# A change to a kernel

A Trainium2 kernel in raw Bass. Each change is traced through the code before it is run; then its result is given, and at the end why.

## The inputs

From the reference program:

~~~python
D_MODEL = 1024
BATCH = 1
SEQ = 512
DEPTH = 1
MEM_LEN = 256
A_HEADS = 4
A_QK_DIM = 64
A_V_DIM = 2 * A_QK_DIM
B_HEADS = 4
B_HEAD_DIM = 64
DILATED_PATTERNS = ((128, 1), (512, 4), (2048, 16))
DILATED_BLK = 128
C_HEADS = 4
C_HEAD_DIM = 64
IDX_HEADS = 8
IDX_DIM = 64
TOPK_MAX = 256
IN_SPLITS = (
    A_HEADS * 2 * A_QK_DIM,
    A_HEADS * 2 * A_QK_DIM,
    A_HEADS * A_V_DIM,
    B_HEADS * B_HEAD_DIM,
    B_HEADS * B_HEAD_DIM,
    B_HEADS * B_HEAD_DIM,
    C_HEADS * C_HEAD_DIM,
    C_HEADS * C_HEAD_DIM,
    C_HEADS * C_HEAD_DIM,
    IDX_HEADS * IDX_DIM,
    IDX_DIM,
    IDX_HEADS,
)
N_IN = 3656
MIX_WIDTH = A_HEADS * A_V_DIM + B_HEADS * B_HEAD_DIM + C_HEADS * C_HEAD_DIM
REL_BUCKETS = 32
REL_MAX_DIST = 2048
N_BIAS_HEADS = A_HEADS + B_HEADS + C_HEADS
MEM_HEADS = 4
MEM_HEAD_DIM = D_MODEL // MEM_HEADS
D_FF = 2816
CONV_WIDTH = 3
Q_BLK = 128
EPS = 1e-6
NEG = -1e30
DEPTH_2 = 2
RMS_EPS = 1e-6
MACARON_WEIGHT = 0.5
N_ODD = DEPTH_2 // 2
def setup_inputs(seed=0):
    out = dict(first_inputs(seed))
    for name, value in second_inputs(seed + 1).items():
        if name != "x":
            out[name + "_2"] = value
    return out
def setup_inputs(seed=0):
    import zlib
    import numpy as np
    out = dict(_drawn_inputs(seed))
    spreads = {}
    factors = {'lam_q1': 8.0,
     'norm_mem': 3.576,
     'pool_scale_2': 3.64,
     'mla_q_norm_g_2': 8.0,
     'mla_kv_norm_g_2': 8.0}
    for name, (base, spread) in spreads.items():
        noise = np.random.default_rng([zlib.crc32(name.encode()), seed]).standard_normal(out[name].shape)
        drawn = base * np.exp(spread * noise) if base else spread * noise
        out[name] = __import__('jax').numpy.asarray(drawn.astype(out[name].dtype))
    for name, factor in factors.items():
        out[name] = (out[name] * factor).astype(out[name].dtype)
    return out
~~~

## The kernel

This version passes the check below. Parts that the changes do not touch are left out, as marked.

~~~python
import math
from contextlib import ExitStack
import numpy as np
import concourse.bass as bass
from concourse import mybir
F32 = mybir.dt.float32
F32R = mybir.dt.float32r
ALU = mybir.AluOpType
ACT = mybir.ActivationFunctionType
AX_X = mybir.AxisListType.X
P = 128
D = 1024
DC = D // P
T = 512
QT = T // P
M = 256
FF = 2816
FC = FF // P
EPS = 1e-6
NEG = -1e30
# ... lines 21 to 23 left out
TWO_PI = 2 * math.pi
TWO_PI_PARTS = (6.28125, 0.0019350051879882812, 3.0199159819567636e-07)
ROUND = 1.5 * 2.0 ** 23
SIN_MAX = 3.1415925
# ... lines 28 to 37 left out
for _name, _n in STREAM:
# ... lines 39 to 48 left out
for _name, _n in OUTPUTS:
    OUT_BASE[_name] = _o
    _o += _n
COLS = {}
_c = 0
for _name, _n in [
    ("norm_mix", 8), ("norm_mem", 8), ("norm_memkv", 8), ("norm_ffn", 8), ("norm_final", 8),
    ("norm_g", 48), ("final_norm_g", 8), ("subln", 1), ("q_norm", 2), ("kv_norm", 1), ("pool_scale", 4),
    ("conv_w", 3 * 2 * FC), ("conv_b", 2 * FC), ("hyena_w", 36), ("hyena_b", 12),
    ("filter_b", 3), ("filter_freq", 3), ("neg_time", 4), ("dft_weight", 1), ("nyquist", 4),
]:
# ... lines 60 to 67 stand in the diff
    return const if i is None else i * step + const
FILT_STEPS = 5
SPEC_DVE = 3 + FILT_STEPS * QT + 1
# ... lines 71 to 77 stand in the diff
class Order:
    def __init__(self, engine, sem):
        self.engine, self.sem, self.n, self.i, self.per = engine, sem, 0, None, 0
    def __call__(self, ins):
        ins.then_inc(self.sem, 1)
        self.n += 1
        self.engine.wait_ge(self.sem, value(self.i, self.per, self.n))
    def loop(self, i, per):
        self.i, self.per, self.begin = i, per, self.n
    def end(self, times):
        assert self.n - self.begin == self.per, (self.n - self.begin, self.per)
        self.n, self.i = self.begin + times * self.per, None
DUMP = []
def build_program(nc, A, out, upto=99):
    ctx = ExitStack()
    packs_total = {1: 32, 2: 40, 3: 72, 4: 140, 5: 208, 6: 232, 7: 368, 8: 388}.get(upto, PACKS)
    def sem(name):
        return ctx.enter_context(nc.semaphore(name))
    def region(start):
        place = {"at": start}
        def put(name, shape, dt=F32):
            n = 4
            for s in shape[1:]:
                n *= s
            n = (n + 31) // 32 * 32
            t = nc.alloc_sbuf_tensor_at(name, shape, dt, offset=place["at"])
            place["at"] += n
            return t
        return put, place
    start = (nc.sbuf_base + 63) // 64 * 64
    put, fixed = region(start)
# ... lines 109 to 113 left out
    ones = put("ones", [P, P])
    rstd = put("rstd", [P, T])
    sumsq = put("sumsq", [P, T])
    scratch_at = fixed["at"]
# ... lines 118 to 124 stand in the diff
    lin_lo = put("lin_lo", [P, DC, T], F32R)
    big_at = fixed["at"]
# ... lines 127 to 132 stand in the diff
    negmax = small[:, 12:16]
    expsum = small[:, 16:20]
    invsum = small[:, 20:24]
    idx_w = small[:, 24:56]
    top8 = small[:, 56:64]
    put, m1 = region(big_at)
# ... lines 139 to 144 left out
    put, m1l = region(lin_at)
# ... lines 146 to 152 left out
    put, m1d = region(big_at + 61440)
# ... lines 154 to 160 left out
    put, m2 = region(big_at)
# ... lines 162 to 173 left out
    put, m2l = region(lin_at)
    mprobs = put("mprobs", [P, 3, M])
    mprobs_t = put("mprobs_t", [P, 2, 2, T])
    put, m3 = region(big_at)
    act_hi = put("act_hi", [P, FC, T], F32R)
    act_lo = put("act_lo", [P, FC, T], F32R)
    m3f = m3["at"]
    gate = put("gate", [P, 2, T])
    up = put("up", [P, 2, T])
    hidden = put("hidden", [P, 2, T])
# ... lines 184 to 191 stand in the diff
    fsum_at = m4["at"]
    fsum = put("fsum", [P, QT, 2, T])
    fdiff = put("fdiff", [P, QT, 2, T])
    spec_at = m4["at"]
    spec_r = put("spec_r", [P, QT, 2, T])
    spec_s = put("spec_s", [P, QT, 2, T])
    spec_n = put("spec_n", [1, 2, T])
    inv_at = m4["at"]
# ... lines 200 to 210 stand in the diff
    pool_count = nc.alloc_sbuf_tensor_at("pool_count", [P, 4, T], F32, offset=inv_at)
    put, m4p = region(scratch_at)
    pool_in = put("pool_in", [P, 16 + T + 16])
# ... lines 214 to 221 stand in the diff
    filt = put("filt", [P, 4 * T])
    filt_sq = put("filt_sq", [P, 4 * T])
    assert m4s["at"] <= spec_at + 32768
    hy_wout = nc.alloc_sbuf_tensor_at("hy_wout", [64, 4 * T], F32, offset=inv_at)
    put, m4f = region(fsum_at)
# ... lines 227 to 231 left out
    put, m4l = region(lin_at)
# ... lines 233 to 237 left out
    put, m4o = region(spec_at)
    o4_hi = put("o4_hi", [P, DC, T], F32R)
    o4_lo = put("o4_lo", [P, DC, T], F32R)
    put, m5 = region(big_at)
# ... lines 242 to 253 left out
    put, m5l = region(lin_at)
    lprobs = put("lprobs", [P, 3, T])
    lprobs_t = put("lprobs_t", [P, 2, QT, T])
    ps = ctx.enter_context(nc.psum_tensor("ps", [P, 8, T], F32))
    STAT = 7
    bias_scratch = nc.dram_tensor("bias_scratch", (12, P, WIDTH), F32, kind="Internal").ap()
    raw_arrived = [sem("raw_even_arrived"), sem("raw_odd_arrived")]
    high_split = sem("high_split")
# ... lines 262 to 268 stand in the diff
    chunk_ready = sem("chunk_ready")
    squares_ready = sem("squares_ready")
    squares_summed = sem("squares_summed")
    stats_ready = sem("stats_ready")
    root_ready = sem("root_ready")
    renormed = sem("renormed")
# ... lines 275 to 282 left out
    hidden_low = sem("hidden_low")
# ... lines 284 to 311 left out
    mem_high = sem("mem_high")
# ... lines 313 to 318 stand in the diff
    hy_act = sem("hy_act")
# ... lines 320 to 358 left out
    SCORE_BANK = (0, 1, STAT)
    block = ctx.enter_context(nc.Block())
# ... lines 361 to 375 stand in the diff
                load(n, i)
        for n in range(packs_total, packs_total + AHEAD):
            load(n, None)
        if upto == 99:
            sp.wait_ge(stored, 16 * DC)
# ... lines 381 to 392 left out
    def _(pe):
# ... lines 394 to 397 left out
        def pack(phase, i, per_body, j, target, rhs, chunk0=0, chunks=8, total=8, ready=None):
# ... lines 399 to 401 left out
            for b in range(chunks):
# ... lines 403 to 409 left out
                mm = pe.matmul(target, wl, hi[:, k, :], start=False, stop=(k == total - 1))
            mm.then_inc(packs_used, 1)
        def stats(s):
# ... lines 413 to 419 stand in the diff
                pack(phase, None, 4, j, ps[:, j, 0:n], rhs, ready=ready if j == 0 else None)
                if j == 0 and s is not None:
                    stats(s)
            if outputs > 4:
                with pe.Fori(1, outputs // 4) as i:
                    for j in range(4):
                        wait_bank(phase, i, 4, j)
                        pack(phase, i, 4, j, ps[:, j, 0:n], rhs)
        def project_out(phase, rhs, ready, packs_each=1, total=8):
            with pe.Fori(0, 2) as i:
                for j in range(4):
                    wait_bank(phase, i, 4, j)
                    for c in range(packs_each):
                        pack(phase, i, 4 * packs_each, packs_each * j + c, ps[:, j, :], rhs, chunk0=8 * c,
                             chunks=min(8, total - 8 * c), total=total, ready=ready if j == 0 else None)
        def attend(A_, scores, turn_blocks, product, extra=None):
            for s in A_.steps(2):
                if s < A_.units:
                    scores(s)
                for u in A_.turned_at(s):
# ... lines 440 to 442 left out
                    source, blocks = turn_blocks(u)
# ... lines 444 to 566 left out
        attend(att2, memory_scores, lambda u: (mprobs[:, u % 3, :], 2), memory_product)
# ... lines 568 to 590 stand in the diff
                if t:
                    pe.wait_ge(hy_dve, 3 + FILT_STEPS * (t - 1) + c + 1)
                pe.matmul(ps[:, c, :], hid[:, t * P:(t + 1) * P], hy_wout[:, c * T:(c + 1) * T],
                          start=True, stop=True).then_inc(hy_pe, 1)
            pe.wait_ge(hy_act, 4 + 2 * (t + 1))
            for c in range(4):
                mm = pe.matmul(ps[:, 4 + c // 2, :], ones[:, :], filt_sq[:, c * T:(c + 1) * T],
                               start=(t == 0 and c % 2 == 0), stop=(t == QT - 1 and c % 2 == 1),
                               skip_group_check=True)
            mm.then_inc(hy_pe, 1)
        n = 0
        pe.wait_ge(hy_dve, 3 + FILT_STEPS * QT)
        for ft in range(QT):
            for part, (tab, src) in enumerate([(dcos, fsum), (dsin, fdiff)]):
                for o in range(2):
                    if n >= 4:
                        pe.wait_ge(hy_dve, SPEC_DVE + n - 3)
# ... lines 608 to 610 left out
                    mm.then_inc(hy_pe, 1)
                    n += 1
        for o in range(2):
            pe.wait_ge(hy_dve, SPEC_DVE + n - 3)
            for t in range(QT):
                mm = pe.matmul(ps[0:1, n % 4, :], col("nyquist", t), fsum[:, t, o, :], start=(t == 0), stop=(t == QT - 1))
# ... lines 617 to 623 stand in the diff
                if n == 0:
                    pe.wait_ge(hy_dve, PARTS_DVE)
                if n >= 2:
                    pe.wait_ge(hy_act, 13 + n - 1)
                for t in range(QT):
                    mm = pe.transpose(ps[:, 4 + n % 2, t * P:(t + 1) * P], src[:, c, t * P:(t + 1) * P], ident[:, :])
                mm.then_inc(hy_pe, 1)
                n += 1
        for o in range(2):
# ... lines 633 to 647 left out
            for t in range(QT):
# ... lines 649 to 657 left out
                if o == 0:
                    mm = pe.matmul(ps[:, 4 + t % 2, :], nyrow[0:1, cut], y_n[0:1, :], start=False, stop=True)
                else:
                    mm = pe.matmul(ps[:, 4 + t % 2, :], y_n[0:1, cut], nyrow[0:1, :], start=False, stop=True)
                mm.then_inc(hy_pe, 1)
        for g in range(4):
            pe.matmul(ps[:, g, :], poolw[:, g, :], pooled[:, g, :], start=True, stop=True).then_inc(hy_pe, 1)
        pe.wait_ge(out_ready, 16)
# ... lines 666 to 676 stand in the diff
        mm.then_inc(lat_sums, 1)
        pe.matmul(ps[:, 5, :], ones[:, :], scratch[:, 2, :], start=True, stop=True).then_inc(lat_sums, 1)
        pe.wait_ge(lat_ready, 3)
        pe.wait_ge(rope_ready, 1)
        pe.wait_ge(outs_done, OUT_BASE["mla_out"])
# ... lines 682 to 738 left out
        pe.wait_ge(att3.head_stored, MLA_HEADS)
# ... lines 740 to 747 stand in the diff
        order = Order(act, act_order)
        def split_high(n, i=None, per=4):
            act.wait_ge(raw_arrived[n % 2], value(i, 8 * per, 16 * (n // 2 + 1)))
            if i is not None or n >= 4:
# ... lines 752 to 758 left out
        def chunk(s, d, i, ready):
            c = 8 * s + d
            row = bass.ds(value(i, 4, d), 1)
            act.wait_ge(ready[0], value(i, 4, ready[1] + d + 1))
# ... lines 763 to 773 stand in the diff
            root(s)
            for j in range(1, 4):
                split_high(base + j)
            if packs > 4:
                with act.Fori(1, packs // 4) as i:
                    for j in range(4):
                        split_high(base + j, i)
        def residual(phase, s, packs_each=1):
            base = PACK_BASE[phase] + AHEAD
            with act.Fori(0, 2) as i:
                for j in range(4):
# ... lines 785 to 791 stand in the diff
                if first:
                    root(s)
                split_high(base + 2 * g + 1, i)
                f = value(i, 2, g)
                if conv:
                    for side in range(2):
                        act.wait_ge(outs_done, value(i, 4, outs + 2 * g + 1 + side))
                        if i is not None or g >= 2:
                            act.wait_ge(hidden_low, value(i, 2, n * FC + g - 1))
                        tile = value(i, 2, g + side * FC)
                        act.activation(conved[:, 2 * g + side, :], padded[:, side, 2:2 + T], ACT.Identity,
                                       scale=cols[:, bass.ds(tile + (COLS["conv_w"] + 2 * 2 * FC), 1)],
                                       bias=cols[:, bass.ds(tile + COLS["conv_b"], 1)]).then_inc(conv_begun, 1)
                    act.wait_ge(conv_gate, value(i, 2, g + 1))
                    g_buf, h_buf = conved[:, 2 * g, :], conved[:, 2 * g + 1, :]
                else:
                    act.wait_ge(outs_done, value(i, 4, outs + 2 * g + 1))
                    g_buf, h_buf = gate[:, g, :], hidden[:, g, :]
                act.activation(g_buf, g_buf, ACT.Silu).then_inc(gate_ready, 1)
                act.wait_ge(hidden_ready, value(i, 2, n * FC + g + 1))
                act.activation(act_hi[:, bass.ds(f, 1), :].rearrange("p a t -> p (a t)"), h_buf, ACT.Copy).then_inc(hidden_high, 1)
            up_step(None, 0, first=True)
            up_step(None, 1)
# ... lines 815 to 822 stand in the diff
        act.dma_start(maskrow[:, :], A["maskrow"]).then_inc(mixer_consts, 16)
        act.dma_start(diagmask[:, :], A["diagmask"]).then_inc(mixer_consts, 16)
        act.dma_start(lamrows[:, :, :], A["lam"].rearrange("(o a) b -> o a b", o=1).broadcast_to([P, 4, 64])).then_inc(mixer_consts, 16)
# ... lines 826 to 832 stand in the diff
        for v in range(8):
# ... lines 834 to 838 left out
        for qt in range(1, QT):
            for h in range(8):
# ... lines 841 to 843 left out
                act.activation(relu[:, n % 2, 0:(qt + 1) * P], ps[:, 4 + n % 2, 0:(qt + 1) * P], ACT.Relu,
                               scale=0.125).then_inc(idx_relu, 1)
# ... lines 846 to 931 left out
               lambda u: (mprobs_t[:, (u // 4) % 2, :, (u % 4) * P:(u % 4 + 1) * P], 2), memory_outs)
# ... lines 933 to 955 stand in the diff
        for t in range(QT):
            if t:
                act.wait_ge(hy_dve, 3 + FILT_STEPS * (t - 1) + 4)
            act.activation(decayed[:, :], absdecay[:, :], ACT.Exp, scale=col("neg_time", t)).then_inc(hy_act, 1)
            act.wait_ge(hy_dve, 3 + FILT_STEPS * t + 4)
            if t:
                act.wait_ge(hy_pe, 3 + 5 * t)
            act.activation(filt_sq[:, :], filt[:, :], ACT.Square).then_inc(hy_act, 1)
        act.wait_ge(hy_pe, 3 + 5 * QT)
        act.dma_start(bias_b[:, :, :], A["hy_bias"].rearrange("(o a) b -> o a b", o=1).broadcast_to([P, 2, T])).then_inc(hy_arrived, 16)
        act.activation(inv_norm[:, :, :], ps[:, 4:6, :], ACT.Sqrt).then_inc(hy_act, 1)
        act.wait_ge(hy_dve, SPEC_DVE + 18)
        act.dma_start(pool_count[:, :, :], A["pool_count"].rearrange("(o a) b -> o a b", o=1).broadcast_to([P, 4, T])).then_inc(hy_arrived, 16)
        base, outs = PACK_BASE["pool_hyena"] + AHEAD, OUT_BASE["pool_hyena"]
# ... lines 970 to 976 stand in the diff
                act.activation(parts[n // 4][:, n % 4, :], window[:, n % 2, 1:1 + T], ACT.Identity,
                               scale=col("hyena_w", 12 + n), bias=col("hyena_b", n)).then_inc(conv_mid, 1)
        n = 0
        for target in (gate0_t, z_t):
            for c in range(4):
                act.wait_ge(hy_pe, 3 + 5 * QT + 18 + n + 1)
                act.activation(target[:, :, c * P:(c + 1) * P], ps[:, 4 + n % 2, :].rearrange("p (t c) -> p t c", c=P),
                               ACT.Copy).then_inc(hy_act, 1)
                n += 1
        for k in range(DC):
# ... lines 987 to 1001 stand in the diff
            act.wait_ge(lat_sums, k + 1)
            act.activation(cq_root[:, k, :], ps[:, 4 + k, :], ACT.Sqrt, scale=1.0 / (256, 128)[k],
                           bias=eps_c).then_inc(lat_rooted, 1)
# ... lines 1005 to 1007 left out
        def up_store(pr, job):
# ... lines 1009 to 1014 left out
            if job < 4:
                buf = head_q if job < 2 else head_k
# ... lines 1017 to 1028 left out
            act.activation(o5_hi[r:r + 64, hd // 2, :], ps[r:r + 64, 6, :], ACT.Copy).then_inc(out_high, 1)
        for job in range(5):
# ... lines 1031 to 1043 stand in the diff
        order = Order(dve, dve_order)
        def chunk(s, d, i, ready):
            c = 8 * s + d
            row = bass.ds(value(i, 4, d), 1)
            dve.wait_ge(ready[0], value(i, 4, ready[1] + d + 1))
            dve.tensor_scalar(gained[:, d % 2, :], x[:, row, :].rearrange("p a t -> p (a t)"),
                              cols[:, bass.ds(value(i, 4, COLS_OF_SET[s] + d), 1)], None, ALU.mult).then_inc(gain_applied, 1)
            dve.wait_ge(chunk_high, value(i, 4, c + 1))
            dve.tensor_tensor(lin_lo[:, row, :].rearrange("p a t -> p (a t)"), gained[:, d % 2, :],
                              lin_hi[:, row, :].rearrange("p a t -> p (a t)").bitcast(F32), ALU.subtract).then_inc(chunk_ready, 1)
            dve.wait_ge(squares_ready, value(i, 4, c + 1))
# ... lines 1055 to 1067 stand in the diff
                    xc = x[:, row, :].rearrange("p a t -> p (a t)")
# ... lines 1069 to 1077 stand in the diff
                    dve.wait_ge(packs_used, value(i, 4, base + 2 * g + side + 1))
                    target = padded[:, side, 2:2 + T] if conv else (gate, up)[side][:, g, :]
                    dve.tensor_tensor(target, ps[:, 2 * g + side, :], rstd[:, :], ALU.mult).then_inc(outs_done, 1)
                done = value(i, 4, outs + 2 * g + 2)
                if conv:
                    dve.wait_ge(outs_done, done)
                    for side in range(2):
                        acc = conved[:, 2 * g + side, :]
                        tile = value(i, 2, g + side * FC)
                        dve.wait_ge(conv_begun, value(i, 4, 2 * g + side + 1))
                        order(dve.scalar_tensor_tensor(
                            out=acc, in0=padded[:, side, 1:1 + T], scalar=cols[:, bass.ds(tile + (COLS["conv_w"] + 2 * FC), 1)],
                            in1=acc, op0=ALU.mult, op1=ALU.add))
                        ins = dve.scalar_tensor_tensor(
                            out=acc, in0=padded[:, side, 0:T], scalar=cols[:, bass.ds(tile + COLS["conv_w"], 1)],
                            in1=acc, op0=ALU.mult, op1=ALU.add)
                        if side == 0:
                            ins.then_inc(conv_gate, 1)
                        else:
                            order(ins)
                    g_buf, u_buf, h_buf = conved[:, 2 * g, :], conved[:, 2 * g + 1, :], conved[:, 2 * g + 1, :]
                else:
                    dve.wait_ge(outs_done, done)
                    g_buf, u_buf, h_buf = gate[:, g, :], up[:, g, :], hidden[:, g, :]
                dve.wait_ge(gate_ready, value(i, 2, n * FC + g + 1))
                dve.tensor_tensor(h_buf, g_buf, u_buf, ALU.mult).then_inc(hidden_ready, 1)
                dve.wait_ge(hidden_high, value(i, 2, n * FC + g + 1))
                low = act_lo[:, bass.ds(f, 1), :].rearrange("p a t -> p (a t)")
                high = act_hi[:, bass.ds(f, 1), :].rearrange("p a t -> p (a t)").bitcast(F32)
                dve.tensor_tensor(low, h_buf, high, ALU.subtract).then_inc(hidden_low, 1)
            if conv:
                order(dve.memset(padded[:, :, 0:2], 0.0))
            with dve.Fori(0, FC // 2) as i:
                order.loop(i, 6 if conv else 0)
# ... lines 1112 to 1124 stand in the diff
                                     scalar=0.0, op0=ALU.mult, op1=ALU.add, accum_out=lamsum[:, n:n + 1]).then_inc(lam_dot, 1)
        norm(0)
        with dve.Fori(0, 7) as i:
            for j in range(4):
                dve.wait_ge(packs_used, value(i, 4, j + 1))
                dve.tensor_tensor(proj[:, bass.ds(value(i, 4, j), 1), :].rearrange("p a t -> p (a t)"), ps[:, j, :],
                                  rstd[:, :], ALU.mult).then_inc(outs_done, 1)
        for j in range(28, 30):
            dve.wait_ge(packs_used, j + 1)
            dve.tensor_tensor(proj[:, j, :], ps[:, j % 4, :], rstd[:, :], ALU.mult).then_inc(outs_done, 1 if j == 28 else 3)
# ... lines 1135 to 1139 left out
        order(dve.scalar_tensor_tensor(out=biasrow[:, 0:512], in0=ps[0:12, 2, :], scalar=8.0, in1=maskrow[:, 0:512],
                                       op0=ALU.mult, op1=ALU.add))
# ... lines 1142 to 1146 left out
        for qt in range(1, QT):
            nk = (qt + 1) * P
            for h in range(8):
# ... lines 1150 to 1152 left out
                if h == 0:
                    ins = dve.tensor_scalar(score, relu[:, n % 2, 0:nk], w, None, ALU.mult)
                else:
                    dve.wait_ge(idx_added, n)
                    ins = dve.scalar_tensor_tensor(out=score, in0=relu[:, n % 2, 0:nk], scalar=w, in1=score,
# ... lines 1158 to 1162 left out
        def top_round(qt, r):
# ... lines 1164 to 1166 left out
            if r == 15:
                ins = dve.tensor_scalar(score, score, 2.0 * NEG, 8.0 * NEG, ALU.is_ge, ALU.mult)
# ... lines 1169 to 1182 left out
        def mixer_scoring(u):
# ... lines 1184 to 1186 left out
            bias = table[:, hd % 2, T - nk:T]
            if hd >= 8 and qt:
                order(dve.tensor_tensor(scratch[:, 0, 0:nk], bias, topmask[:, TOP_AT[qt]:TOP_AT[qt] + nk], ALU.add))
                bias = scratch[:, 0, 0:nk]
# ... lines 1191 to 1193 left out
            for b in slots:
                ins = dve.tensor_tensor_reduce(out=probs[:, b, 0:nk], in0=ps[:, b, 0:nk], in1=bias, scale=-0.125,
# ... lines 1196 to 1284 left out
                dve.tensor_tensor(o2_lo[:, k, :], ps[:, 2 + c, :], o2_hi[:, k, :].bitcast(F32), ALU.subtract).then_inc(out_ready, 1)
        attend(att2, plain_scoring(att2, M), plain_norming(att2, mprobs), memory_lows)
# ... lines 1287 to 1316 stand in the diff
                dve.wait_ge(hy_act, 4 + 2 * t)
                dve.wait_ge(hy_dve, 3 + FILT_STEPS * t)
            for c in range(4):
                cut = slice(c * T, (c + 1) * T)
                dve.wait_ge(hy_pe, 3 + 5 * t + c + 1)
                ins = dve.tensor_tensor(filt[:, cut], ps[:, c, :], decayed[:, cut], ALU.mult)
                if t == 0 and c % 2:
                    order(ins)
                    ins = dve.memset(filt[0:1, cut], 0.0)
                ins.then_inc(hy_dve, 1)
# ... lines 1327 to 1335 left out
        for ft in range(QT):
            weight = col("dft_weight") if ft == 0 else 2.0 / (2 * T)
            for part, spec in enumerate((spec_r, spec_s)):
                for o in range(2):
                    dve.wait_ge(hy_pe, first + n + 1)
                    target = spec[:, ft, o, :]
                    if part == 0:
                        order(dve.tensor_tensor(target, ps[:, n % 4, :], inv_norm[:, o, :], ALU.mult))
                        order(dve.tensor_tensor(target, target, bias_b[:, o, :], ALU.add))
                        dve.tensor_scalar(target, target, weight, None, ALU.mult).then_inc(hy_dve, 1)
                    else:
                        dve.scalar_tensor_tensor(out=target, in0=ps[:, n % 4, :], scalar=weight, in1=inv_norm[:, o, :],
                                                 op0=ALU.mult, op1=ALU.mult).then_inc(hy_dve, 1)
                    n += 1
        for o in range(2):
            dve.wait_ge(hy_pe, first + n + 1)
            order(dve.tensor_tensor(spec_n[0:1, o, :], ps[0:1, n % 4, :], inv_norm[0:1, o, :], ALU.mult))
# ... lines 1353 to 1359 stand in the diff
        base = PACK_BASE["pool_hyena"]
        for g in range(4):
            dve.wait_ge(packs_used, base + g + 1)
            dve.tensor_tensor(pool_in[:, 16:16 + T], ps[:, g, :], rstd[:, :], ALU.mult).then_inc(outs_done, 1)
            dve.wait_ge(outs_done, OUT_BASE["pool_hyena"] + g + 1)
# ... lines 1365 to 1370 left out
            half = 1 << g
# ... lines 1372 to 1387 left out
        for o in range(2):
# ... lines 1389 to 1401 left out
            for t in range(QT):
# ... lines 1403 to 1405 left out
                else:
# ... lines 1407 to 1409 left out
                    dve.tensor_tensor(o4[:, k % 2, :], ps[:, 4 + t % 2, :], gate1_f[:, t, :], ALU.mult).then_inc(hy_dve, 1)
                    dve.wait_ge(hy_dve, CONV_DVE + CONV_STEPS * o + 5 + t + 1)
# ... lines 1412 to 1414 left out
        for g in range(4):
            k = 4 + g
            dve.wait_ge(out_ready, 8 + k - 1)
            dve.wait_ge(hy_pe, first + 18 + g + 1)
# ... lines 1419 to 1432 stand in the diff
            dve.tensor_tensor(cq[:, j, :], ps[:, j, :], rstd[:, :], ALU.mult).then_inc(outs_done, 1)
        dve.wait_ge(packs_used, base + 4)
        dve.tensor_tensor(roped[64:P, :], ps[64:P, 3, :], rstd[64:P, :], ALU.mult).then_inc(outs_done, 1)
        dve.wait_ge(outs_done, OUT_BASE["mla_down"] + 4)
        dve.wait_ge(lat_arrived, 16)
        order(dve.tensor_tensor(scratch[64:96, 3, :], roped[96:128, :], rope[96:128, :], ALU.mult))
        order(dve.tensor_tensor(roped[64:96, :], roped[64:96, :], rope[64:96, :], ALU.mult))
        for b in range(4):
            ins = dve.tensor_tensor(head_k[64:96, b, :], roped[64:96, :], scratch[64:96, 3, :], ALU.add)
# ... lines 1442 to 1449 left out
        for k, gain in enumerate([small[:, 64:65], small[:, 65:66], col("kv_norm")]):
# ... lines 1451 to 1455 left out
        def rotation(pr, job):
# ... lines 1457 to 1465 left out
            dve.tensor_tensor(q, q, roped[64:96, :], ALU.add).then_inc(up_roped, 1)
# ... lines 1467 to 1474 left out
        dve.wait_ge(rope_ready, 1)
# ... lines 1476 to 1486 stand in the diff
        DUMP[0](nc, _L)
# ... lines 1488 to 1499 left out
def shape_constants():
# ... lines 1501 to 1509 left out
    count = (near <= 128).astype(int) + (near % 4 == 0) + (near % 16 == 0)
# ... lines 1511 to 1532 left out
def kernel(**inputs):
# ... lines 1534 to 1548 left out
    def ffn(layer, which):
        at = (layer, which)
# ... lines 1551 to 1590 left out
    feeds, A = {}, {}
    for name, a in arrays.items():
        feeds[f"in_{name}"] = np.ascontiguousarray(a)
        A[name] = nc.dram_tensor(f"in_{name}", a.shape, mybir.dt.from_np(a.dtype), kind="ExternalInput").ap()
# ... lines 1595 to 1599 left out
~~~

## The check

Each version is built for the chip and then run in the instruction-level simulator with its race detector on. The run must end, and the outputs must be finite and agree with the reference within bounds. A version can fail by a data race, a semaphore race, a deadlock, NaN or inf, wrong values, a read of memory that it has not written, or a refusal by the build. The simulator fills memory that was never written with NaN and refuses most reads of bytes that still belong to an earlier tile.

## Change 1, to the kernel above

~~~diff
--- before.py
+++ after.py
@@ -60,8 +60,8 @@
     COLS[_name] = _c
     _c += _n
 N_COLS = _c
-COLS_OF_SET = [COLS["norm_mix"], COLS["norm_mem"], COLS["norm_ffn"], COLS["norm_ffn"]] + \
-    [COLS["norm_g"] + 8 * _n for _n in range(6)] + [COLS["final_norm_g"]]
+COLS_OF_SET = [COLS["norm_mix"], COLS["norm_mem"], COLS["norm_ffn"], N_COLS] + \
+    [COLS["norm_g"] + 8 * _n for _n in range(1, 6)] + [COLS["final_norm_g"]]
 AQ, AK, BQ, BK, CQ, CK, IQ, IK, IW, AV, BV, CV = 0, 4, 8, 10, 12, 14, 16, 20, 21, 22, 26, 28
 N_MIXER = 30
 def value(i, step, const):
@@ -71,7 +71,7 @@
 PARTS_DVE = SPEC_DVE + 18 + 1
 CONV_DVE = PARTS_DVE
 CONV_STEPS = 2 * QT + 1
-HY_LOADS = 10
+HY_LOADS = 6
 DIFF_SUMS = 23
 DIFF_SCALED = 30
 TOP_AT = (0, 0, 2 * P, 5 * P)
@@ -118,7 +118,7 @@
     scratch = put("scratch", [P, 4, T])
     squares = scratch[:, 0:2, :]
     gained = scratch[:, 2:4, :]
-    cols = put("cols", [P, N_COLS])
+    cols = put("cols", [P, N_COLS + DC])
     small = put("small", [P, 96])
     lin_at = fixed["at"]
     lin_hi = put("lin_hi", [P, DC, T], F32R)
@@ -127,6 +127,7 @@
     end = nc.sbuf_usable_end
     def col(name, n=0, rows=P):
         return cols[0:rows, COLS[name] + n:COLS[name] + n + 1]
+    eps2_c = small[:, 66:67]
     eps_c, lam_c, neglam_c = small[:, 0:1], small[:, 1:2], small[:, 2:3]
     lamsum = small[:, 4:6]
     lamexp = small[:, 6:8]
@@ -184,8 +185,17 @@
     assert m3["at"] <= end, (m3["at"], end)
     put, m3c = region(m3f)
     padded = put("padded", [P, 2, 2 + T])
+    conved_at = m3c["at"]
     conved = put("conved", [P, 4, T])
-    assert m3c["at"] <= end, (m3c["at"], end)
+    gained_sq = nc.alloc_sbuf_tensor_at("gained_sq", [P, T], F32, offset=conved_at)
+    gained_squares = nc.alloc_sbuf_tensor_at("gained_squares", [P, 2, T], F32, offset=conved_at + 4 * T)
+    tail_at = (end - 4 * (T + T + 3 * 64)) // 32 * 32
+    put, mt = region(tail_at)
+    hid = put("hid", [64, T])
+    fw = put("fw", [64, 3, 64])
+    zpos_at = mt["at"]
+    zpos = put("zpos", [33, T])
+    assert max(m3["at"], m3c["at"]) <= tail_at, (m3["at"], m3c["at"], tail_at)
     put, m4 = region(big_at)
     dcos = put("dcos", [P, QT, T])
     dsin = put("dsin", [P, QT, T])
@@ -200,11 +210,8 @@
     inv_norm = put("inv_norm", [P, 2, T])
     bias_b = put("bias_b", [P, 2, T])
     nyrow = put("nyrow", [1, T])
-    yn_at = m4["at"]
-    y_n = put("y_n", [1, T])
+    y_n = nc.alloc_sbuf_tensor_at("y_n", [1, T], F32, offset=zpos_at)
     poolw = put("poolw", [P, 4, P])
-    hid = put("hid", [64, T])
-    fw = put("fw", [64, 3, 64])
     window_at = m4["at"]
     window = put("window", [P, 2, T + 2])
     o4 = nc.alloc_sbuf_tensor_at("o4", [P, 2, T], F32, offset=window_at)
@@ -214,8 +221,7 @@
     pool_a = put("pool_a", [P, 16 + T + 16])
     pool_b = put("pool_b", [P, 16 + T + 16])
     assert m4p["at"] <= scratch_at + 8192
-    zpos = nc.alloc_sbuf_tensor_at("zpos", [33, T], F32, offset=yn_at)
-    assert m4["at"] <= end, (m4["at"], end)
+    assert m4["at"] <= tail_at, (m4["at"], tail_at)
     put, m4s = region(spec_at)
     absdecay = put("absdecay", [P, 4 * T])
     decayed = put("decayed", [P, 4 * T])
@@ -262,7 +268,7 @@
     low_split = sem("low_split")
     packs_used = sem("packs_used")
     outs_done = sem("outs_done")
-    x_arrived = [sem("x_low_arrived"), sem("x_high_arrived")]
+    x_arrived = [sem(f"x_quarter{q}_arrived") for q in range(4)]
     consts_arrived = sem("consts_arrived")
     gain_applied = sem("gain_applied")
     chunk_high = sem("chunk_high")
@@ -313,6 +319,12 @@
     mem_ready = sem("mem_ready")
     memv_turned = sem("memv_turned")
     memv_stored = sem("memv_stored")
+    gained_squared = sem("gained_squared")
+    gained_summed = sem("gained_summed")
+    both_sums = sem("both_sums")
+    final_sums = sem("final_sums")
+    final_rooted = sem("final_rooted")
+    mlp_arrived = sem("mlp_arrived")
     hy_arrived = sem("hy_arrived")
     hy_pe = sem("hy_pe")
     hy_dve = sem("hy_dve")
@@ -361,15 +373,19 @@
     LIN = (lin_hi, lin_lo)
     @block.sync
     def _(sp):
-        for half in range(2):
-            sp.dma_start(x[:, 4 * half:4 * half + 4, :], A["x_t"][:, 4 * half:4 * half + 4, :]).then_inc(x_arrived[half], 16)
+        def load_x(q):
+            sp.dma_start(x[:, 2 * q:2 * q + 2, :], A["x_t"][:, 2 * q:2 * q + 2, :]).then_inc(x_arrived[q], 16)
         def load(n, i):
             m = value(i, 4, n)
             if i is not None or n >= 2:
                 sp.wait_ge(low_split, value(i, 4, n - 1))
             sp.dma_start(raw[:, n % 2, :], A["packs"][bass.ds(m, 1), :, :].rearrange("a p f -> p (a f)")
                          if i is not None else A["packs"][n]).then_inc(raw_arrived[n % 2], 16)
-        for n in range(4):
+        load_x(0)
+        load(0, None)
+        for q in range(1, 4):
+            load_x(q)
+        for n in range(1, 4):
             load(n, None)
         with sp.Fori(0, packs_total // 4 - 1) as i:
             for n in range(4, 8):
@@ -413,7 +429,11 @@
             pe.wait_ge(squares_summed, 8 * (s + 1))
             if s:
                 pe.wait_ge(root_ready, s)
-            pe.matmul(ps[:, STAT, :], ones[:, :], sumsq[:, :], start=True, stop=True).then_inc(stats_ready, 1)
+            if s == 3:
+                pe.wait_ge(both_sums, 1)
+                pe.matmul(ps[:, 6, :], ones[:, :], sumsq[:, :], start=True, stop=True).then_inc(final_sums, 1)
+            source = gained_sq if s == 3 else sumsq
+            pe.matmul(ps[:, STAT, :], ones[:, :], source[:, :], start=True, stop=True).then_inc(stats_ready, 1)
         def project(phase, outputs, rhs, ready, s=None, n=T):
             for j in range(4):
                 wait_bank(phase, None, 4, j)
@@ -568,23 +588,27 @@
         project_out("memory_out", (o2_hi, o2_lo), (out_ready, 0))
         if upto < 4:
             return
-        def feed_forward(name, s, hidden_base):
-            project(name + "_up", 2 * FC, LIN, (chunk_ready, 8 * s), s=s)
-            project_out(name + "_down", (act_hi, act_lo), (hidden_low, hidden_base), packs_each=3, total=FC)
-        feed_forward("conv", 2, 0)
-        if upto < 5:
-            return
-        stats(3)
-        feed_forward("ffn0", 4, FC)
-        if upto < 6:
-            return
-        pe.wait_ge(hy_arrived, 16 * HY_LOADS)
-        for l in range(3):
-            if l:
+        def filter_layer(l):
+            if l == 0:
+                pe.wait_ge(mlp_arrived, 16 * 4)
+            else:
                 pe.wait_ge(hy_act, l)
             w = fw[0:33, 0, :] if l == 0 else fw[:, l, :]
             rhs = zpos[:, :] if l == 0 else hid[:, :]
             pe.matmul(ps[0:64, 4 + l % 2, :], w, rhs, start=True, stop=True).then_inc(hy_pe, 1)
+        def feed_forward(name, s, hidden_base, layer=None):
+            project(name + "_up", 2 * FC, LIN, (chunk_ready, 8 * s), s=s)
+            if layer is not None:
+                filter_layer(layer)
+            project_out(name + "_down", (act_hi, act_lo), (hidden_low, hidden_base), packs_each=3, total=FC)
+        feed_forward("conv", 2, 0, layer=0)
+        if upto < 5:
+            return
+        filter_layer(1)
+        feed_forward("ffn0", 3, FC, layer=2)
+        if upto < 6:
+            return
+        pe.wait_ge(hy_arrived, 16 * HY_LOADS)
         pe.wait_ge(hy_act, 3)
         for t in range(QT):
             for c in range(4):
@@ -617,7 +641,7 @@
             mm.then_inc(hy_pe, 1)
             n += 1
         pe.wait_ge(hy_dve, SPEC_DVE + n)
-        project("pool_hyena", 16, LIN, (chunk_ready, 40), s=5)
+        project("pool_hyena", 16, LIN, (chunk_ready, 32), s=4)
         n = 0
         for src in (gate0_f, z_f):
             for c in range(4):
@@ -666,11 +690,11 @@
         project_out("pool_hyena_out", (o4_hi, o4_lo), None)
         if upto < 7:
             return
-        feed_forward("ffn1", 6, 2 * FC)
-        feed_forward("ffn2", 7, 3 * FC)
+        feed_forward("ffn1", 5, 2 * FC)
+        feed_forward("ffn2", 6, 3 * FC)
         if upto < 8:
             return
-        project("mla_down", 4, LIN, (chunk_ready, 64), s=8)
+        project("mla_down", 4, LIN, (chunk_ready, 56), s=7)
         pe.wait_ge(lat_squares, 1)
         for k in range(2):
             mm = pe.matmul(ps[:, 4, :], ones[:, :], scratch[:, k, :], start=(k == 0), stop=(k == 1))
@@ -740,8 +764,8 @@
         project_out("mla_out", (o5_hi, o5_lo), None)
         if upto < 9:
             return
-        feed_forward("ffn3", 9, 4 * FC)
-        stats(10)
+        feed_forward("ffn3", 8, 4 * FC)
+        stats(9)
         return
     @block.scalar
     def _(act):
@@ -763,11 +787,18 @@
             if i is not None or c >= 2:
                 act.wait_ge(squares_summed, value(i, 4, c - 1))
             act.activation(squares[:, d % 2, :], x[:, row, :].rearrange("p a t -> p (a t)"), ACT.Square).then_inc(squares_ready, 1)
+            if s == 3:
+                act.activation(gained_squares[:, d % 2, :], x[:, row, :].rearrange("p a t -> p (a t)"), ACT.Square,
+                               scale=cols[:, bass.ds(value(i, 4, COLS["norm_final"] + d), 1)]).then_inc(gained_squared, 1)
             act.wait_ge(gain_applied, value(i, 4, c + 1))
             act.activation(lin_hi[:, row, :].rearrange("p a t -> p (a t)"), gained[:, d % 2, :], ACT.Copy).then_inc(chunk_high, 1)
         def root(s):
             act.wait_ge(stats_ready, s + 1)
-            act.activation(rstd[:, :], ps[:, STAT, :], ACT.Sqrt, scale=1.0 / D, bias=eps_c).then_inc(root_ready, 1)
+            act.activation(rstd[:, :], ps[:, STAT, :], ACT.Sqrt, scale=1.0 / D,
+                           bias=eps2_c if s == 3 else eps_c).then_inc(root_ready, 1)
+            if s == 3:
+                act.wait_ge(final_sums, 1)
+                act.activation(scratch[:, 0, :], ps[:, 6, :], ACT.Sqrt, scale=1.0 / D, bias=eps_c).then_inc(final_rooted, 1)
         def project(phase, packs, s):
             base = PACK_BASE[phase] + AHEAD
             split_high(base)
@@ -785,7 +816,10 @@
                     for c in range(packs_each):
                         split_high(base + packs_each * j + c, i, 4 * packs_each)
                     chunk(s, j, i, (outs_done, OUT_BASE[phase]))
-        def feed_forward(n, name, s, conv=False):
+        def filter_layer(l):
+            act.wait_ge(hy_dve, l + 1)
+            act.activation(hid[:, :], hid[:, :], ACT.Sin).then_inc(hy_act, 1)
+        def feed_forward(n, name, s, conv=False, layer=None):
             base, outs = PACK_BASE[name + "_up"] + AHEAD, OUT_BASE[name + "_up"]
             def up_step(i, g, first=False):
                 split_high(base + 2 * g, i)
@@ -815,8 +849,10 @@
             with act.Fori(1, FC // 2) as i:
                 up_step(i, 0)
                 up_step(i, 1)
+            if layer is not None:
+                filter_layer(layer)
             residual(name + "_down", s + 1, packs_each=3)
-        act.dma_start(cols[:, :], A["cols"]).then_inc(consts_arrived, 16)
+        act.dma_start(cols[:, 0:N_COLS], A["cols"]).then_inc(consts_arrived, 16)
         act.dma_start(ident[:, :], A["ident"]).then_inc(consts_arrived, 16)
         act.dma_start(onehot[:, :], A["onehot"]).then_inc(mixer_consts, 16)
         act.dma_start(relb[:, :], A["rel_bias"]).then_inc(mixer_consts, 16)
@@ -826,7 +862,7 @@
         for n in range(AHEAD):
             split_high(n)
         for d in range(DC):
-            chunk(0, d, None, (x_arrived[d // 4], 15 - d))
+            chunk(0, d, None, (x_arrived[d // 2], 15 - d))
         project("mixer", 32, 0)
         act.wait_ge(lam_dot, 2)
         act.activation(lamexp, lamsum, ACT.Exp).then_inc(lam_exp, 1)
@@ -933,23 +969,18 @@
         residual("memory_out", 2)
         if upto < 4:
             return
-        feed_forward(0, "conv", 2, conv=True)
+        for buf, name in [(zpos[:, :], "zpos"), (fw[0:33, 0, :], "fw1"), (fw[:, 1, :], "fw2"), (fw[:, 2, :], "fw3")]:
+            act.dma_start(buf, A[name]).then_inc(mlp_arrived, 16)
+        feed_forward(0, "conv", 2, conv=True, layer=0)
         if upto < 5:
             return
-        root(3)
-        for d in range(DC):
-            chunk(4, d, None, (renormed, 0))
-        feed_forward(1, "ffn0", 4)
+        filter_layer(1)
+        feed_forward(1, "ffn0", 3, layer=2)
         if upto < 6:
             return
-        for part, (buf, name) in enumerate([(dcos[:, :, :], "dcos"), (dsin[:, :, :], "dsin"), (zpos[:, :], "zpos"),
-                                            (fw[0:33, 0, :], "fw1"), (fw[:, 1, :], "fw2"), (fw[:, 2, :], "fw3"),
-                                            (hy_wout[:, :], "fw_out"), (nyrow[:, :], "nyrow"), (poolw[:, :, :], "pool_w")]):
+        for part, (buf, name) in enumerate([(dcos[:, :, :], "dcos"), (dsin[:, :, :], "dsin"), (hy_wout[:, :], "fw_out"), (nyrow[:, :], "nyrow"), (poolw[:, :, :], "pool_w")]):
             act.dma_start(buf, A[name]).then_inc(hy_arrived, 16)
         act.dma_start(absdecay[:, :], A["decay"].broadcast_to([P, 4 * T])).then_inc(hy_arrived, 16)
-        for l in range(3):
-            act.wait_ge(hy_dve, l + 1)
-            act.activation(hid[:, :], scratch[0:64, 1, :], ACT.Sin).then_inc(hy_act, 1)
         act.wait_ge(hy_arrived, 16 * HY_LOADS)
         act.activation(absdecay[:, :], absdecay[:, :], ACT.Abs).then_inc(hy_act, 1)
         act.wait_ge(hy_act, 4)
@@ -970,7 +1001,7 @@
         for j in range(16):
             split_high(base + j)
             if j == 0:
-                root(5)
+                root(4)
             if j >= 4:
                 n = j - 4
                 act.wait_ge(outs_done, outs + j + 1)
@@ -987,15 +1018,15 @@
             kk = (k + 4) % 8
             act.wait_ge(mixed_ready, k + 1)
             act.activation(o4_hi[:, kk, :], o4[:, k % 2, :], ACT.Copy).then_inc(out_high, 1)
-        residual("pool_hyena_out", 6)
+        residual("pool_hyena_out", 5)
         if upto < 7:
             return
-        feed_forward(2, "ffn1", 6)
-        feed_forward(3, "ffn2", 7)
+        feed_forward(2, "ffn1", 5)
+        feed_forward(3, "ffn2", 6)
         if upto < 8:
             return
         act.dma_start(rope[64:P, :], A["rope"]).then_inc(lat_arrived, 16)
-        project("mla_down", 4, 8)
+        project("mla_down", 4, 7)
         act.wait_ge(outs_done, OUT_BASE["mla_down"] + 3)
         act.activation(scratch[:, 0:3, :], cq[:, :, :], ACT.Square).then_inc(lat_squares, 1)
         for k in range(2):
@@ -1031,13 +1062,13 @@
             up_store(0, job)
         attend(att3, plain_exps(att3, lprobs, T),
                lambda u: (lprobs_t[:, (u // 4) % 2, :, (u % 4) * P:(u % 4 + 1) * P], 4), latent_outs, extra=latent_extra)
-        residual("mla_out", 9)
+        residual("mla_out", 8)
         if upto < 9:
             return
-        feed_forward(4, "ffn3", 9)
-        root(10)
+        feed_forward(4, "ffn3", 8)
+        root(9)
         for d in range(DC):
-            act.wait_ge(renormed, 8 + d + 1)
+            act.wait_ge(renormed, d + 1)
             act.dma_start(out[:, d, :], x[:, d, :]).then_inc(stored, 16)
     @block.vector
     def _(dve):
@@ -1055,13 +1086,19 @@
             if i is not None or c >= 1:
                 dve.wait_ge(squares_summed, value(i, 4, c))
             dve.tensor_tensor(sumsq[:, :], sumsq[:, :], squares[:, d % 2, :], ALU.add).then_inc(squares_summed, 1)
+            if s == 3:
+                dve.wait_ge(gained_squared, value(i, 4, d + 1))
+                order(dve.tensor_tensor(gained_sq[:, :], gained_sq[:, :], gained_squares[:, d % 2, :], ALU.add))
         def norm(s):
             dve.wait_ge(root_ready, s + 1)
             order(dve.reciprocal(rstd[:, :], rstd[:, :]))
+            if s == 3:
+                dve.wait_ge(final_sums, 1)
             order(dve.memset(sumsq[:, :], 0.0))
         def residual(phase, s, packs_each=1, factor=1.0):
             base, outs = PACK_BASE[phase], OUT_BASE[phase]
             with dve.Fori(0, 2) as i:
+                order.loop(i, 4 if s == 3 else 0)
                 for j in range(4):
                     row = bass.ds(value(i, 4, j), 1)
                     dve.wait_ge(packs_used, value(i, 4 * packs_each, base + packs_each * (j + 1)))
@@ -1069,9 +1106,26 @@
                     dve.scalar_tensor_tensor(out=xc, in0=ps[:, j, :], scalar=factor, in1=xc, op0=ALU.mult,
                                              op1=ALU.add).then_inc(outs_done, 1)
                     chunk(s, j, i, (outs_done, outs))
-        def feed_forward(n, name, s, conv=False, factor=0.5):
+            order.end(2)
+        def filter_layer(l):
+            a, r = ps[0:64, 4 + l % 2, :], hid[:, :]
+            dve.wait_ge(hy_pe, l + 1)
+            order(dve.tensor_scalar(a, a, col("filter_b", l, 64), col("filter_freq", l, 64), ALU.add, ALU.mult))
+            order(dve.tensor_scalar(r, a, 1.0 / TWO_PI, ROUND, ALU.mult, ALU.add))
+            order(dve.tensor_scalar(r, r, -ROUND, None, ALU.add))
+            for part in TWO_PI_PARTS:
+                order(dve.scalar_tensor_tensor(out=a, in0=r, scalar=-part, in1=a, op0=ALU.mult, op1=ALU.add))
+            dve.tensor_scalar(r, a, SIN_MAX, -SIN_MAX, ALU.min, ALU.max).then_inc(hy_dve, 1)
+        def feed_forward(n, name, s, conv=False, factor=0.5, layer=None):
             base, outs = PACK_BASE[name + "_up"], OUT_BASE[name + "_up"]
             norm(s)
+            if s == 3:
+                dve.wait_ge(final_rooted, 1)
+                order(dve.reciprocal(scratch[:, 0, :], scratch[:, 0, :]))
+                for d in range(DC):
+                    ins = dve.scalar_tensor_tensor(out=x[:, d, :], in0=x[:, d, :], scalar=col("norm_final", d),
+                                                   in1=scratch[:, 0, :], op0=ALU.mult, op1=ALU.mult)
+                order(ins)
             def up_step(i, g):
                 f = value(i, 2, g)
                 for side in range(2):
@@ -1112,13 +1166,20 @@
                 up_step(i, 0)
                 up_step(i, 1)
             order.end(FC // 2)
+            if layer is not None:
+                filter_layer(layer)
+            if conv:
+                order(dve.memset(gained_sq[:, :], 0.0))
             residual(name + "_down", s + 1, packs_each=3, factor=factor)
         order(dve.memset(ones[:, :], 1.0))
         order(dve.memset(eps_c, EPS))
         order(dve.memset(sumsq[:, :], 0.0))
+        order(dve.memset(eps2_c, EPS * EPS))
         dve.wait_ge(consts_arrived, 32)
+        order(dve.tensor_tensor(cols[:, N_COLS:N_COLS + DC], cols[:, COLS["norm_final"]:COLS["norm_final"] + DC],
+                                cols[:, COLS["norm_g"]:COLS["norm_g"] + DC], ALU.mult))
         for d in range(DC):
-            chunk(0, d, None, (x_arrived[d // 4], 15 - d))
+            chunk(0, d, None, (x_arrived[d // 2], 15 - d))
         dve.wait_ge(mixer_consts, 16 * 5)
         for n in range(2):
             dve.tensor_tensor_reduce(out=lamprod[:, n, :], in0=lamrows[:, 2 * n, :], in1=lamrows[:, 2 * n + 1, :], scale=1.0,
@@ -1287,30 +1348,15 @@
         residual("memory_out", 2)
         if upto < 4:
             return
-        feed_forward(0, "conv", 2, conv=True, factor=1.0)
+        feed_forward(0, "conv", 2, conv=True, factor=1.0, layer=0)
         if upto < 5:
             return
-        def renorm(s, gain, count):
-            norm(s)
-            for d in range(DC):
-                dve.scalar_tensor_tensor(out=x[:, d, :], in0=x[:, d, :], scalar=col(gain, d), in1=rstd[:, :], op0=ALU.mult,
-                                         op1=ALU.mult).then_inc(renormed, 1)
-                if s == 3:
-                    chunk(4, d, None, (renormed, 0))
-        renorm(3, "norm_final", 0)
-        feed_forward(1, "ffn0", 4)
+        dve.scalar_tensor_tensor(out=gained_sq[:, :], in0=sumsq[:, :], scalar=EPS, in1=gained_sq[:, :], op0=ALU.mult,
+                                 op1=ALU.add).then_inc(both_sums, 1)
+        filter_layer(1)
+        feed_forward(1, "ffn0", 3, layer=2)
         if upto < 6:
             return
-        for l in range(3):
-            a, r = scratch[0:64, 0, :], scratch[0:64, 1, :]
-            dve.wait_ge(hy_pe, l + 1)
-            order(dve.tensor_scalar(a, ps[0:64, 4 + l % 2, :], col("filter_b", l, 64), col("filter_freq", l, 64), ALU.add, ALU.mult))
-            order(dve.tensor_scalar(r, a, 1.0 / TWO_PI, ROUND, ALU.mult, ALU.add))
-            order(dve.tensor_scalar(r, r, -ROUND, None, ALU.add))
-            order(dve.scalar_tensor_tensor(out=a, in0=r, scalar=-TWO_PI_PARTS[0], in1=a, op0=ALU.mult, op1=ALU.add))
-            order(dve.scalar_tensor_tensor(out=a, in0=r, scalar=-TWO_PI_PARTS[1], in1=a, op0=ALU.mult, op1=ALU.add))
-            order(dve.scalar_tensor_tensor(out=a, in0=r, scalar=-TWO_PI_PARTS[2], in1=a, op0=ALU.mult, op1=ALU.add))
-            dve.tensor_scalar(r, a, SIN_MAX, -SIN_MAX, ALU.min, ALU.max).then_inc(hy_dve, 1)
         for t in range(QT):
             dve.wait_ge(hy_act, 4 + 2 * t + 1)
             if t:
@@ -1353,7 +1399,7 @@
             order(dve.tensor_tensor(spec_n[0:1, o, :], spec_n[0:1, o, :], bias_b[0:1, o, :], ALU.add))
             dve.tensor_scalar(spec_n[0:1, o, :], spec_n[0:1, o, :], 1.0 / (2 * T), None, ALU.mult).then_inc(hy_dve, 1)
             n += 1
-        norm(5)
+        norm(4)
         order(dve.memset(window[:, :, :], 0.0))
         order(dve.memset(pool_in[:, :], 0.0))
         dve.wait_ge(hy_arrived, 16 * (HY_LOADS + 2))
@@ -1419,14 +1465,14 @@
             dve.tensor_scalar(o4[:, k % 2, :], ps[:, g, :], col("pool_scale", g), None, ALU.mult).then_inc(mixed_ready, 1)
             dve.wait_ge(out_high, 16 + k + 1)
             dve.tensor_tensor(o4_lo[:, g, :], o4[:, k % 2, :], o4_hi[:, g, :].bitcast(F32), ALU.subtract).then_inc(out_ready, 1)
-        residual("pool_hyena_out", 6)
+        residual("pool_hyena_out", 5)
         if upto < 7:
             return
-        feed_forward(2, "ffn1", 6)
-        feed_forward(3, "ffn2", 7)
+        feed_forward(2, "ffn1", 5)
+        feed_forward(3, "ffn2", 6)
         if upto < 8:
             return
-        norm(8)
+        norm(7)
         base = PACK_BASE["mla_down"]
         for j in range(3):
             dve.wait_ge(packs_used, base + j + 1)
@@ -1476,11 +1522,14 @@
         rotation(0, 0)
         rotation(0, 1)
         attend(att3, plain_scoring(att3, T), plain_norming(att3, lprobs), latent_lows, extra=latent_extra)
-        residual("mla_out", 9)
+        residual("mla_out", 8)
         if upto < 9:
             return
-        feed_forward(4, "ffn3", 9)
-        renorm(10, "final_norm_g", 8)
+        feed_forward(4, "ffn3", 8)
+        norm(9)
+        for d in range(DC):
+            dve.scalar_tensor_tensor(out=x[:, d, :], in0=x[:, d, :], scalar=col("final_norm_g", d), in1=rstd[:, :],
+                                     op0=ALU.mult, op1=ALU.mult).then_inc(renormed, 1)
     _L = dict(locals())
     ctx.close()
     if DUMP:
~~~

### Trace

1. Hunks in order.
- `COLS_OF_SET`: 10 sets, set 3 at column `N_COLS`, `norm_g` from 1.
- `HY_LOADS` 10 to 6.
- `cols` gains 8 columns; `eps2_c` is `small[:, 66:67]`.
- `gained_sq`, `gained_squares` alias `conved`; `hid`, `fw`, `zpos` move to a tail region; `y_n` aliases `zpos`.
- Semaphores: four `x_arrived`, six new ones. SP: x in quarters, interleaved with pack 0.
- PE: `stats(3)` writes banks 6 and 7; filter layers move into and between the feed-forwards (banks 4, 5); sets are renumbered.
- ACT: second Square for set 3, a second root, in-place Sin on `hid`, four `mlp_arrived` loads.
- DVE: accumulation of `gained_sq`, order counting in `residual`, scaling of x by `scratch[:, 0, :]`, product columns, `both_sums`, final scaling.

2. Algebra. With S the sum of x² and G the sum of (g·x)², the first norm has r1² = 1/(S/D+eps). The second mean square is r1²·G/D, so r1·r2 = 1/sqrt(G/D + eps·S/D + eps²). The code forms `gained_sq = EPS*sumsq + gained_sq`, scales by 1/D and adds `eps2_c` = EPS². This agrees. The lin input is x times `norm_final*norm_g[0:8]`, the product column. The residual x is scaled by `norm_final` and by 1/sqrt(S/D+eps) from bank 6. Values agree.

3. Set numbers. New list: 0 mix, 1 mem, 2 ffn, 3 product, 4..8 `norm_g` 1..5, 9 final. ffn0 s=3, pool 4 (chunk_ready 32), ffn1 5, ffn2 6, mla 7 (56), ffn3 8, `stats(9)`. From `conv_down` on, `residual` targets are 3, 4, 5, 6, 7, 8, 9, one each. `stats(3)` waits squares_summed 32, reached after the chunks of set 3, and root_ready 3, reached after sets 0..2. `renormed` now starts from zero, and ACT waits `d + 1`. Consistent.

4. x loading. `(x_arrived[d // 2], 15 - d)` plus d+1 gives 16 for every d, and each quarter increments its own semaphore by 16. Loads 2 and 3 still wait low_split 1 and 2, after packs 0 and 1 are issued. No stall.

5. Could ACT overwrite `gained_squares[:, d % 2, :]` while DVE reads it? The wait `squares_summed >= c-1` covers only the sumsq add of chunk c-2, which precedes its gained_sq add. But ACT first waits outs_done for output d. DVE raises that with its x update, issued after `order` waited for the gained_sq add of d-1. For d=2 that covers d=0 and 1; at i=1, d=0 (chunk 4) it covers chunk 3. Ordered.

6. Order counts. `order.loop(i, 4)` for s=3: each of 4 chunks has one `order`, so n-begin=4 and `end(2)` adds 8. Waits are i·4+begin+1..4. Other sets have per=0 and no order in the body. `gained_squared` waits 1..4, then 5..8; ACT increments 8. Correct.

7. Alias of `conved`. `gained_sq` is conved[0] and `gained_squares` conved[1..2]. DVE's memset follows the last up step; ACT's Silu on conved[0] had been waited for by `gate_ready`. ACT's first write to `gained_squares` follows an outs_done that DVE raises after its last reads of conved. For ffn0, these bytes overlap `up` and `hidden`, from m3f+4128 to m3f+10272. DVE first writes `up` after `norm(3)`, which waits root_ready 4, hence after PE read `gained_sq` for bank 7. Closed.

8. sumsq into `both_sums`: DVE reads sumsq without a wait on squares_summed 32. Is that a same-engine read-after-write? Between them lies the gained_sq add of the last chunk, whose completion `order` waits for. The Trainium skill gives VectorE a strict FIFO and says that one intervening DVE op removes the stale read. The same rests under the eight x scalings with only the last ordered. The memset of sumsq in `norm(3)` waits `final_sums`, so PE has read it; PE waits both_sums before either matmul. Closed on these terms.

9. `scratch[:, 0, :]`. ACT writes it after stats_ready 4, which follows squares_summed 32, so DVE's reads of squares are over. DVE waits `final_rooted`, inverts in place with `order`, scales x, orders the last. The next writer is ACT's chunk of set 4, behind ffn0_down's outs_done. x is scaled only after all ACT reads of set 3. Closed.

10. Filter layers. PE layer 0 waits mlp_arrived 64, from four DMAs that ACT issues after `residual("memory_out", 2)`, when PE, by outs_done, no longer reads the earlier region. hy_pe 1 releases DVE; hy_dve 1 releases ACT's Sin; hy_act 1 releases PE layer 1; likewise for 2. DVE overwrites `hid` only after hy_pe l+1, when PE's read is done. The PSUM operand `a` is fp32, with one PSUM tensor input per instruction, all at partition 0. Bank 4 in layer 2 waits hy_act 2, long after layer 0's reads. Meanwhile projections use banks 0..3 and statistics 6 and 7, so no collision.

11. Cycle check. PE layer 0 comes after all up packs; ACT has by then split `AHEAD` beyond them, and DVE's up steps need only ACT's silu and copies. All three engines then meet in layer 0 before residual. For layer 1, DVE issues both_sums first, PE needs only hy_act 1, then `stats(3)`. Layer 2 has layer 0's form. No cycle. The count of hy_act, hy_dve and hy_pe after three layers is still 3, as `SPEC_DVE` and `pe.wait_ge(hy_act, 3)` assume.

12. `HY_LOADS`: dcos, dsin, fw_out, nyrow, pool_w and absdecay are 6; bias and pool_count make the later +2. ACT issues them after ffn0's residual, so banks 0..3 and act_hi are free once PE's wait passes.

13. Space. The tail needs 2048+768+2048 = 4864 bytes, as defined. m4 is now 16384+32768+32768+4096+8192+2048+2048+4128 = 102432; formerly 4864 more for y_n, hid, fw, that is 107296. m3c is 90112+4128+8192 = 102432, equal to m4. So the requirement grows by 32 bytes for `cols` (343 to 351 columns, 1376 to 1408) plus rounding below 32. The left-out fixed buffers prevent an absolute total; a build refusal needs a slack under 64 bytes. Other regions also shift by 32 bytes.

14. `eps2_c` at column 66: printed users reach 0..63, 64 and 65. Any user of 66 in left-out lines cannot be judged. The product columns are written after consts_arrived 32, with order, before set 3; the DMA fills only `0:N_COLS`. `y_n` reuses zpos after layer 0's read.

15. Weighing: no printed line gives a certain fault. The riskiest new access is ACT's reuse of `gained_squares`, closed by `act.wait_ge(ready[0], ...)` behind DVE's `order`. Remaining doubts are the space limit (32 bytes or a little more) and same-engine order on DVE. The forecast is a pass.

Verdict before the run: it passes the check (chance of passing: 80 in 100).

### Result

The version passed the check.

## Why change 1 passed

A near version read memory that it had not written, or went out of bounds:

~~~text
RuntimeError: Attempt to read data for sbuf tensor hid_102 (id: 59) accessed memory that's potentially conflicting with
  - gained_squares_101 (line 190, 
~~~

From that version to this one:

~~~diff
--- before.py
+++ after.py
@@ -186,7 +186,8 @@
     put, m3c = region(m3f)
     padded = put("padded", [P, 2, 2 + T])
+    conved_at = m3c["at"]
     conved = put("conved", [P, 4, T])
-    gained_sq = nc.alloc_sbuf_tensor_at("gained_sq", [P, T], F32, offset=m3f + 4 * (2 + T) * 4)
-    gained_squares = nc.alloc_sbuf_tensor_at("gained_squares", [P, 2, T], F32, offset=m3f + 4 * (2 + T) * 4 + 4 * T)
+    gained_sq = nc.alloc_sbuf_tensor_at("gained_sq", [P, T], F32, offset=conved_at)
+    gained_squares = nc.alloc_sbuf_tensor_at("gained_squares", [P, 2, T], F32, offset=conved_at + 4 * T)
     tail_at = (end - 4 * (T + T + 3 * 64)) // 32 * 32
     put, mt = region(tail_at)
~~~

The easiest place to break was the address of the two new buffers, which borrow `conved`'s bytes next to the relocated `hid`. `padded` is 2·514·4 = 4112 bytes, padded to 4128, so `conved_at` is `m3f` + 4128 and `conved` ends at `m3f` + 12320. With `offset=conved_at`, `gained_sq` covers `m3f` + 4128 to 6176. With `offset=conved_at + 4 * T`, `gained_squares` covers 6176 to 10272. Both lie inside `conved`, whose end the assert against `tail_at` covers.

The near version wrote `m3f + 4 * (2 + T) * 4`, which is `m3f` + 8224: the factor is 4 rows, where `padded` has 2. There `gained_squares` ran from 10272 to 14368, 2048 bytes past the end of `conved`. The assert compares only `m3["at"]` and `m3c["at"]`, so it let that through. `hid` starts at `tail_at`, and the message names a `hid` read conflicting with `gained_squares`, so `tail_at` lay below `m3f` + 14368.

The read is likely the layer 1 matmul on `hid`, after ACT's set 3 Squares overwrote it. The rule comes from the message: in most reads, bytes read under one tensor's name must not since have been taken by another's.

The trace in hindsight. The forecast was right. Step 7 decided it: it placed `gained_sq` in conved[0] and `gained_squares` in conved[1..2], ending at `m3f` + 10272, and step 13's sum puts the end of m3c at `m3f` + 12320, which the assert keeps at or below `tail_at`. Step 15 ranked the double-buffer reuse of step 5 as riskiest; the near run points to placement instead. Step 11 says too little where it has DVE's up steps need only ACT's silu and copies: in the conv feed-forward they also wait for `conv_begun`, which ACT raises with its Identity activations. ACT waits there only for `outs_done` and for an earlier step's `hidden_low`, so its conclusion of no cycle stands. 

The result settles step 13's doubt about 32 bytes more for `cols`: the build had room. It also settles, for this check, step 14's doubt about column 66, which rested on left-out lines. The same-engine order of step 8 passed the simulator; it rests on `order`'s wait for the gained_sq add, which DVE issued after the last sumsq add; on a chip it is not run.

To carry over. When a new buffer is aliased by a hand-computed offset onto an existing region, add up its start and end in bytes against the tensor that it borrows, and check that the region's assert covers that end before the next live tensor.
